# A change to a kernel

A Trainium2 kernel in raw Bass. Each change is traced through the code before it is run; then its result is given, and at the end why.

## The inputs

From the reference program:

~~~python
D_MODEL = 1024
BATCH = 1
SEQ = 512
DEPTH = 2
CHUNK = 64
D_FF = 2816
FFN_RES = 0.5
D_CONV = D_MODEL // 2
CONV_A_WIDTH = 31
N_HEADS_B = 8
HEAD_DIM = 64
D_ATTN = N_HEADS_B * HEAD_DIM
Q_BLOCK = 128
CONV_C_WIDTH = 3
D_SHORT = D_MODEL
N_EVEN = (DEPTH + 1) // 2
N_ODD = DEPTH // 2
D_IN_EVEN = 2 * D_CONV + 3 * D_ATTN + N_HEADS_B
D_IN_ODD = 3 * D_SHORT
EPS = 1e-6
kernel_name = "hybrid_conformer_fox_shortconv_trunk"
_drawn_inputs = setup_inputs
def setup_inputs(seed: int = 0) -> dict:
    key = jax.random.key(seed)
    ks = iter(jax.random.split(key, 32))
    f32 = jnp.float32
    def nrm(shape, fan_in):
        return jax.random.normal(next(ks), shape, f32) * (fan_in ** -0.5)
    def gain(shape):
        return 1.0 + 0.02 * jax.random.normal(next(ks), shape, f32)
    return {
        "x": jax.random.normal(next(ks), (BATCH, SEQ, D_MODEL), f32),
        "ffn1_norm": gain((DEPTH, D_MODEL)),
        "ffn1_w_gate": nrm((DEPTH, D_MODEL, D_FF), D_MODEL),
        "ffn1_w_up": nrm((DEPTH, D_MODEL, D_FF), D_MODEL),
        "ffn1_w_down": nrm((DEPTH, D_FF, D_MODEL), D_FF),
        "mix_norm": gain((DEPTH, D_MODEL)),
        "ffn2_norm": gain((DEPTH, D_MODEL)),
        "ffn2_w_gate": nrm((DEPTH, D_MODEL, D_FF), D_MODEL),
        "ffn2_w_up": nrm((DEPTH, D_MODEL, D_FF), D_MODEL),
        "ffn2_w_down": nrm((DEPTH, D_FF, D_MODEL), D_FF),
        "ev_w_in": nrm((N_EVEN, D_MODEL, D_IN_EVEN), D_MODEL),
        "ev_b_f": jax.random.uniform(next(ks), (N_EVEN, N_HEADS_B), f32, 1.0, 5.0),
        "ev_conv_w": nrm((N_EVEN, CONV_A_WIDTH, D_CONV), CONV_A_WIDTH),
        "ev_conv_b": 0.01 * jax.random.normal(next(ks), (N_EVEN, D_CONV), f32),
        "ev_conv_norm": gain((N_EVEN, D_CONV)),
        "ev_q_norm": gain((N_EVEN, HEAD_DIM)),
        "ev_k_norm": gain((N_EVEN, HEAD_DIM)),
        "ev_w_out": nrm((N_EVEN, D_CONV + D_ATTN, D_MODEL), D_CONV + D_ATTN),
        "od_w_in": nrm((N_ODD, D_MODEL, D_IN_ODD), D_MODEL),
        "od_conv_w": nrm((N_ODD, CONV_C_WIDTH, D_SHORT), CONV_C_WIDTH),
        "od_w_out": nrm((N_ODD, D_SHORT, D_MODEL), D_SHORT),
    }
def setup_inputs(seed=0):
    import zlib
    import numpy as np
    out = dict(_drawn_inputs(seed))
    spreads = {}
    factors = {'ffn1_norm': 3.495,
     'ffn2_norm': 4.824,
     'ev_conv_b': 5.274,
     'ev_conv_norm': 4.657,
     'ev_q_norm': 8.0,
     'ev_k_norm': 8.0}
    for name, (base, spread) in spreads.items():
        noise = np.random.default_rng([zlib.crc32(name.encode()), seed]).standard_normal(out[name].shape)
        drawn = base * np.exp(spread * noise) if base else spread * noise
        out[name] = __import__('jax').numpy.asarray(drawn.astype(out[name].dtype))
    for name, factor in factors.items():
        out[name] = (out[name] * factor).astype(out[name].dtype)
    return out
~~~

## The kernel

This version passes the check below. Parts that the changes do not touch are left out, as marked.

~~~python
import math
from contextlib import ExitStack
import concourse.bass as bass
from concourse import mybir
P = 128
BANKS = 8
EPS = 1e-6
MASKED = -1.0e30
class Phase:
    def __init__(self, kind, units, row_tiles, **more):
        self.kind, self.units, self.row_tiles = kind, units, row_tiles
        self.groups = units // 4
        self.norm = more.get("norm")
        self.next_norm = more.get("next_norm")
        self.gate = more.get("gate")
        self.source = more.get("source")
        self.weights = more.get("weights")
        self.factor = more.get("factor", 1.0)
        self.next = None
def plan(phases):
    unit = pair = gate_act = h = 0
    for n, ph in enumerate(phases):
# ... lines 23 to 33 left out
def trunk(nc, t_in, out):
    f32, f32r = mybir.dt.float32, mybir.dt.float32r
    ACT, ALU, AX = mybir.ActivationFunctionType, mybir.AluOpType, mybir.AxisListType
    x_in = t_in["x"]
    _, S, D = x_in.shape
    FF = t_in["ffn1_w_gate"].shape[2]
    CONV = t_in["ev_conv_w"].shape[2]
    TAPS = t_in["ev_conv_w"].shape[1]
    TAPS_C = t_in["od_conv_w"].shape[1]
    HEADS = t_in["ev_b_f"].shape[1]
    HD = t_in["ev_q_norm"].shape[1]
    ATT = HEADS * HD
    KD, KF, TB = D // P, FF // P, S // P
    CB, AB = CONV // P, ATT // P
    HALF = KF // 2
    QK = 2 * AB
    w = {k: v[0] if v.shape[0] == 1 else v for k, v in t_in.items() if k.startswith(("ev_w", "od_w"))}
    def swiglu(name, layer, norm, next_norm):
        return [
            Phase("pair", 2 * KF, KD, norm=norm, gate="silu",
                  weights=(t_in[name + "_w_gate"][layer], 0, t_in[name + "_w_up"][layer], 0)),
            Phase("resid", 2 * KD, HALF, next_norm=next_norm, source="h", factor=0.5,
                  weights=t_in[name + "_w_down"][layer]),
        ]
# ... lines 58 to 71 left out
    A_GATE, QKP, VP, A_OUT = phases[2], phases[3], phases[4], phases[5]
    LAST = phases[-1]
    TOTAL = LAST.unit0 + LAST.units
    base = -(-nc.sbuf_base // 64) * 64
    end = [base]
    def room(nbytes):
        at = end[0]
        end[0] += -(-nbytes // 32) * 32
        return at
    def at(name, shape, dt, offset):
        return nc.alloc_sbuf_tensor_at(name, shape, dt, offset=offset)
    def own(name, shape, dt=f32):
        return at(name, shape, dt, room(4 * math.prod(shape[1:])))
    ROW = 4 * S
    SLOT = P * HALF
    x = own("x", [P, KD, S])
    XG = room(2 * KD * ROW)
    xg_hi, xg_lo = at("xg_hi", [P, KD, S], f32r, XG), at("xg_lo", [P, KD, S], f32r, XG + KD * ROW)
    H = room(2 * KF * ROW)
# ... lines 91 to 94 left out
    GATE, ACTED, SCALED, HID = room(2 * ROW), room(2 * ROW), room(ROW), room(ROW)
# ... lines 96 to 102 left out
    WIDE = 2 * P
    ident, ones = own("ident", [P, P]), own("ones", [P, P])
    ident_r, mask_r = own("ident_r", [P, P], f32r), own("mask_r", [P, P + WIDE], f32r)
    GAINS = 6 * KD
    GAIN_COL = [(n % 3 * 2 + n // 3) * KD for n in range(6)]
    FIRST = 2 * KD
    V_CB, V_CN, V_OD = GAINS, GAINS + CB, GAINS + 2 * CB
    V_Q = V_OD + TAPS_C * KD
    NVEC = V_Q + 2
    vec = own("vec", [P, NVEC])
    conv_w = own("conv_w", [P, TAPS * CB])
    qk_gain = own("qk_gain", [P, 2])
    head_sel = own("head_sel", [P, QK, 2 * HEADS])
# ... lines 116 to 124 left out
    vec_rows = at("vec_rows", [NVEC - FIRST, P], f32, H + TB * D * 4 + 4 * P)
    conv_rows = at("conv_rows", [TAPS * CB, P], f32, H + TB * D * 4 + 8 * P)
    q_hi, q_lo = at("q_hi", [P, AB, S], f32r, H), at("q_lo", [P, AB, S], f32r, H + AB * ROW)
    k_hi, k_lo = at("k_hi", [P, AB, S], f32r, H + 2 * AB * ROW), at("k_lo", [P, AB, S], f32r, H + 3 * AB * ROW)
    VAT = H + 4 * AB * ROW
    v_hi, v_lo = at("v_hi", [P, TB, ATT], f32r, VAT), at("v_lo", [P, TB, ATT], f32r, VAT + TB * ATT * 4)
    wf_hi, wf_lo = at("wf_hi", [P, KD, P], f32r, VAT), at("wf_lo", [P, KD, P], f32r, VAT + KD * P * 4)
    CAT = VAT + 2 * TB * ATT * 4
# ... lines 133 to 135 left out
    AIN = CAT + 2 * KD * ROW
    a_in = at("a_in", [P, CB, S], f32, AIN)
    assert AIN + CB * ROW <= H + 2 * KF * ROW
    a_mean, a_root = at("a_mean", [P, S], f32, ACTED), at("a_root", [P, S], f32, ACTED + ROW)
    a_rough, a_corr = at("a_rough", [P, S], f32, SCALED), at("a_corr", [P, S], f32, HID)
    a_nrm = at("a_nrm", [P, 2, S], f32, ACTED)
    a_act = [at(f"a_act{b}", [P, S], f32, off)
             for b, off in enumerate((SCALED, HID, AIN + 2 * ROW, AIN + 3 * ROW))]
    assert HID == SCALED + ROW
    NORM_AT = H + (AB + 2) * ROW
    h_rough, h_corr = at("h_rough", [2 * HEADS, S], f32, NORM_AT), at("h_corr", [2 * HEADS, S], f32, NORM_AT + ROW)
    h_mean, h_root = (at(name, [2 * HEADS, S], f32, H + (2 * AB + 2 + n) * ROW)
                      for n, name in enumerate(("h_mean", "h_root")))
    head_rstd = at("head_rstd", [2 * HEADS, S], f32, H + (4 * AB - 1) * ROW)
    head_fan = at("head_fan", [2 * HEADS, QK, P], f32, SCALED)
    qk_nrm = at("qk_nrm", [P, 2, S], f32, ACTED)
    lf = [at(f"lf{i}", [HEADS, S], f32, H + (AB + i) * ROW) for i in range(4)]
    NPROD = 4
    tap_prod = at("tap_prod", [P, NPROD, S], f32, CAT + CB * ROW)
    CP = P
    row_sel = at("row_sel", [CP, HEADS, P], f32r, GATE)
    cum_r, ncum_r = at("cum_r", [CP, S], f32r, AIN), at("ncum_r", [CP, S], f32r, AIN + ROW)
    NPR = 4
    probs = at("probs", [P, NPR, S], f32, CAT + KD * ROW)
    pt_hi = [at(f"pt_hi{i}", [P, TB, S], f32r, XG + 2 * i * TB * ROW) for i in range(2)]
    pt_lo = [at(f"pt_lo{i}", [P, TB, S], f32r, XG + (2 * i + 1) * TB * ROW) for i in range(2)]
    y_hi, y_lo = at("y_hi", [P, KD, S], f32r, H), at("y_lo", [P, KD, S], f32r, H + KD * ROW)
    c_in = at("c_in", [P, KD, S], f32, H + 2 * KD * ROW)
    c_out = at("c_out", [P, KD, S], f32, H + 3 * KD * ROW)
    fin = at("fin", [P, 2, S], f32, XG)
    out_rows = at("out_rows", [P, 2, TB, P], f32, XG + 2 * ROW)
    assert end[0] <= nc.sbuf_top, (end[0], nc.sbuf_top)
    DVE_TILES, ACT_TILES = list(range(1, CB - 1)), [0, CB - 1]
    TAPS_A, TAPS_QK = [0, 7, 9, 7], [3, 5, 5, 5, 4, 0, 5, 3]
    TAPS_LEFT = TAPS * len(DVE_TILES) - sum(TAPS_A) - sum(TAPS_QK)
    ACT_TAPS_A, ACT_TAPS_QK = [0, 6, 7, 7], [3, 1, 4, 4, 4, 4, 4, 4]
    ACT_TAPS_V = TAPS * len(ACT_TILES) - sum(ACT_TAPS_A) - sum(ACT_TAPS_QK)
    SCALE_LAG, TURN_LAG = 2, 4
    PV_LAG, OUT_LAG = TURN_LAG + 1, TURN_LAG + 1 + TB
    Q_ORDER = [3, 0, 2, 1]
    STEPS = HEADS * TB + OUT_LAG
    TAPS_T = [3] * (TAPS_LEFT // 3) + [TAPS_LEFT % 3]
    NEXT_SPLIT = 16
    A_SUM = len(TAPS_T) + 2
    A_ROOT = A_SUM + 1
    A_SCALE = A_ROOT + TB
    A_NRM = [A_SCALE + n for n in (3, 4, 6, 7)]
    A_SILU = [A_NRM[1] + 1, A_NRM[3] + 1]
    HEAD_ORDER = [half * AB + j for j in range(AB) for half in range(2)]
    CUM_AT = 6
    V_FANS = [(0, 2), (0, 3), (2, 1), (2, 3), (3, 1), (3, 3)]
    SRC = {"h": (h_hi, h_lo), "cat": (cat_hi, cat_lo), "y": (y_hi, y_lo)}
    def raws(ap):
        return ap.bitcast(f32)
    with ExitStack() as ctx:
        bank = [ctx.enter_context(nc.psum_tensor(f"bank{i}", [P, S], f32)) for i in range(BANKS)]
        def sem(name):
            return ctx.enter_context(nc.semaphore(name))
        x_arrived = [sem(f"x_arrived{i}") for i in range(4)]
        first_arrived, first_turned, first_ready = sem("first_arrived"), sem("first_turned"), sem("first_ready")
        tap_made, tap_added = sem("tap_made"), sem("tap_added")
        vec_arrived, conv_arrived, wf_arrived = sem("vec_arrived"), sem("conv_arrived"), sem("wf_arrived")
        w_arrived = [sem(f"w_arrived{i}") for i in range(4)]
# ... lines 199 to 220 left out
        qk_out, qk_sq, qk_sum = sem("qk_out"), sem("qk_sq"), sem("qk_sum")
        qk_mean, qk_root, qk_rstd, qk_fanned = sem("qk_mean"), sem("qk_root"), sem("qk_rstd"), sem("qk_fanned")
        qk_scaled, qkhi_ready, qklo_ready = sem("qk_scaled"), sem("qkhi_ready"), sem("qklo_ready")
        vhi_ready, vlo_ready = sem("vhi_ready"), sem("vlo_ready")
# ... lines 225 to 238 left out
        def unit_view(ph, tensor, slot):
            if ph.kind == "v":
                return tensor[:, slot, 0:2 * ATT].rearrange("p (k n) -> p k n", k=2)
            return tensor[:, slot, 0:ph.row_tiles * P].rearrange("p (k n) -> p k n", k=ph.row_tiles)
        @block.sync
        def _(sp):
# ... lines 245 to 267 left out
            QD = D // len(x_arrived)
# ... lines 269 to 283 left out
        def _(pool):
# ... lines 285 to 301 left out
            def add_squares(norm):
                if norm:
                    pool.wait_ge(ssq_done, norm)
                    pool.memset(sq_sum[:, :], 0.0).then_inc(sq_cleared, 1)
                pool.wait_ge(sq_cleared, norm + 1)
                with pool.Fori(0, KD // 2) as g:
                    for half in range(2):
                        pool.wait_ge(sq_ready, g * 2 + (KD * norm + half + 1))
                        pool.tensor_tensor(sq_sum[:, :], sq_sum[:, :], sq[:, half, :], ALU.add)\
                            .then_inc(sq_added, 1)
                        pool.wait_ge(sq_added, g * 2 + (KD * norm + half + 1))
            pool_taps = [0]
            def add_taps(n):
                for m in range(pool_taps[0], min(pool_taps[0] + n, TAPS * len(ACT_TILES))):
                    b, shift = ACT_TILES[m // TAPS], m % TAPS
                    if shift == 0:
                        continue
                    p = m - m // TAPS - 1
                    pool.wait_ge(tap_made, m + 1)
                    if p:
                        pool.wait_ge(tap_added, p)
                    pool.tensor_tensor(conv[:, b, shift:S], conv[:, b, shift:S], tap_prod[:, p % NPROD, 0:S - shift],
                                       ALU.add).then_inc(tap_added, 1)
                pool_taps[0] += n
            def gates(ph):
                pool.wait_ge(rstd_ready, ph.norm + 1)
                n = ph.units // 2
                def one(f, par):
                    src = gate if ph.gate == "none" else acted
                    if ph.gate == "none":
                        pool.wait_ge(gate_scaled, f + (ph.pair0 + 1))
                    else:
                        pool.wait_ge(gate_acted, f + (ph.act0 + 1))
                    if not isinstance(f, int) or ph.pair0 + f > 0:
                        pool.wait_ge(pair_out, f + ph.pair0)
                    pool.tensor_tensor(scaled[:, :], src[:, par, :], rstd[:, :], ALU.mult).then_inc(gate_ready, 1)
                one(0, 0)
                one(1, 1)
                if ph is A_GATE:
                    add_taps(ACT_TAPS_A[1])
                    for f in range(2, n):
                        one(f, f % 2)
                        add_taps(ACT_TAPS_A[f])
                    return
                with pool.Fori(1, n // 2) as g:
                    for par in range(2):
                        one(g * 2 + par, par)
            for ph in phases:
# ... lines 350 to 362 left out
                if ph is A_GATE:
                    pool.wait_ge(pair_out, ph.pair0 + CB)
                    pool.memset(head_fan[:, :, :], 0.0).then_inc(fan_ready, 1)
                    pool.wait_ge(fan_ready, 1)
                    view = head_fan[:, :, :].rearrange("r t (a c) -> r t a c", a=2)
                    pool.affine_select(out=view, in_=view, compare_op=ALU.not_equal, fill=1.0, base=0,
                                       pattern=[[-2, QK], [-1, 2], [0, HD]], channel_multiplier=1)\
# ... lines 370 to 378 left out
                                           channel_multiplier=1).then_inc(rsel_ready if off == CP - 32 else rsel_step, 1)
                    for n in range(QK):
                        add_taps(ACT_TAPS_QK[n])
                        if n == CUM_AT - 1:
                            pool.wait_ge(conv_done, 1)
                            pool.memset(raws(cum_r[:, :]), 0.0).then_inc(cum_cleared, 1)
                            pool.memset(raws(ncum_r[:, :]), 0.0).then_inc(cum_cleared, 1)
                if ph is VP:
                    add_taps(ACT_TAPS_V)
                    pool.wait_ge(unit_done, ph.unit0 + ph.units)
                    for pt in pt_hi + pt_lo:
                        pool.memset(raws(pt[:, TB - 1, S - WIDE:S - P]), 0.0).then_inc(pt_cleared, 1)
                    pool.wait_ge(ssq_done, 2)
                    for b in range(1, CB):
                        pool.wait_ge(a_sq, b + 1)
                        if b > 1:
                            pool.wait_ge(a_added, b - 1)
                        first = sq[:, 0, :] if b == 1 else sq_sum[:, :]
                        pool.tensor_tensor(sq_sum[:, :], first, sq[:, b % 2, :], ALU.add).then_inc(a_added, 1)
                if ph.kind == "resid" and ph.next_norm is not None:
                    if ph is A_OUT:
                        pool.wait_ge(a_sum, 1)
                    add_squares(ph.next_norm)
        @block.scalar
        def _(act):
# ... lines 404 to 423 left out
            def split_hi(ph, g, u):
                if u >= 4 and isinstance(g, int) and g == ph.groups - 1:
                    ph, g, u = ph.next, 0, u - 4
                    if ph is None:
                        return
                n = ph.row_tiles * P
                i = ph.unit0 + u if not isinstance(g, int) else ph.unit0 + u + 4 * g
                if isinstance(g, int):
                    act.wait_ge(w_arrived[u % 4], 16 * (i // 4 + 1))
                    if i >= 2:
                        act.wait_ge(unit_done, i - 1)
                else:
                    act.wait_ge(w_arrived[u % 4], g * 16 + 16 * (i // 4 + 1))
                    act.wait_ge(unit_done, g * 4 + (i - 1))
                act.activation(w_hi[:, u % 2, 0:n], raw[:, u % 4, 0:n], ACT.Copy).then_inc(whi_ready, 1)
            def new_x(j, half, norm):
                act.wait_ge(x_new, j + (KD * norm + 1))
                if not isinstance(j, int) or KD * norm + j >= 2:
                    act.wait_ge(sq_added, j + (KD * norm - 1))
                one = bass.ds(j, 1)
                act.activation(xg_hi[:, one, :], x[:, one, :], ACT.Copy, scale=vec[:, bass.ds(j + GAIN_COL[norm], 1)])\
                    .then_inc(xhi_ready, 1)
                act.activation(sq[:, half:half + 1, :], x[:, one, :], ACT.Square).then_inc(sq_ready, 1)
            def norm_root(ready, n, mean, out_root, done):
                act.wait_ge(ready, n)
                act.activation(out_root, mean, ACT.Sqrt).then_inc(done, 1)
# ... lines 450 to 477 left out
            def run_groups(ph, group):
                peeled = 2 if ph is LAST else 1
                for g in range(min(peeled, ph.groups)):
                    group(g)
                if ph.groups - 1 > peeled:
                    with act.Fori(peeled, ph.groups - 1) as g:
                        group(g)
                if ph.groups > peeled:
                    group(ph.groups - 1)
            def resid(ph):
                per_tile = 2 if ph.row_tiles == HALF else 1
                def group(g):
                    for u in range(4):
                        split_hi(ph, g, u + 2)
                        if u % per_tile == per_tile - 1 and ph.next_norm is not None:
                            j = g * (4 // per_tile) + u // per_tile
                            new_x(j, (u // per_tile) % 2, ph.next_norm)
                        if ph is LAST and u % 2 == 1:
                            send(g * 2 + u // 2 - 1, 1 - u // 2)
# ... lines 497 to 515 left out
            act_taps = [0]
            def conv_taps(n):
                for m in range(act_taps[0], min(act_taps[0] + n, TAPS * len(ACT_TILES))):
                    b, shift = ACT_TILES[m // TAPS], m % TAPS
                    k = TAPS - 1 - shift
                    wk = conv_w[:, k * CB + b:k * CB + b + 1]
                    if shift == 0:
                        act.wait_ge(pair_out, A_GATE.pair0 + b + 1)
                        act.activation(conv[:, b, :], a_in[:, b, :], ACT.Identity, scale=wk,
                                       bias=vec[:, V_CB + b:V_CB + b + 1]).then_inc(tap_made, 1)
                        continue
                    p = m - m // TAPS - 1
                    if p >= NPROD:
                        act.wait_ge(tap_added, p - NPROD + 1)
                    act.activation(tap_prod[:, p % NPROD, 0:S - shift], a_in[:, b, 0:S - shift], ACT.Copy,
                                   scale=wk).then_inc(tap_made, 1)
                act_taps[0] += n
            def qk_high(n):
                t = HEAD_ORDER[n]
                dst = q_hi if t < AB else k_hi
                act.wait_ge(qk_scaled, n + 1)
                act.activation(dst[:, t % AB, :], qk_nrm[:, n % 2, :], ACT.Copy,
                               scale=qk_gain[:, t // AB:t // AB + 1]).then_inc(qkhi_ready, 1)
            def norm_squares(b, n):
                if n >= 2:
                    act.wait_ge(a_added, 1)
                act.activation(sq[:, n % 2, :], conv[:, b, :], ACT.Square).then_inc(a_sq, 1)
            def conv_silu(b):
                act.wait_ge(a_scaled, b + 1)
                act.activation(a_act[b][:, :], a_nrm[:, b % 2, :], ACT.Silu,
                               scale=vec[:, V_CN + b:V_CN + b + 1]).then_inc(a_acted, 1)
                act.wait_ge(a_acted, b + 1)
                act.activation(cat_hi[:, b, :], a_act[b][:, :], ACT.Copy).then_inc(ahi_ready, 1)
            def attention(ph):
                for t in range(STEPS):
                    if NEXT_SPLIT <= t < NEXT_SPLIT + 2:
                        split_hi(ph, 0, 4 + t - NEXT_SPLIT)
                    if t < HEADS * TB:
                        n = (Q_ORDER[t % TB] + 1) * P
                        act.wait_ge(max_ready, t + 1)
                        if t >= NPR:
                            act.wait_ge(probs_turned, t - NPR + 1)
                        act.activation(probs[:, t % NPR, 0:n], bank[t % 3][:, 0:n], ACT.Exp,
                                       bias=neg_max[:, t:t + 1], accum_out=row_sum[:, t:t + 1]).then_inc(exp_done, 1)
                    if 0 <= t - TURN_LAG < HEADS * TB:
                        tt = t - TURN_LAG
                        h, qb = tt // TB, Q_ORDER[tt % TB]
                        act.wait_ge(probs_turned, tt + 1)
                        if h >= 2:
                            act.wait_ge(pv_done, h - 1)
                        act.activation(pt_hi[h % 2][:, 0:qb + 1, qb * P:(qb + 1) * P],
                                       bank[4 + tt % 2][:, 0:(qb + 1) * P].rearrange("p (k q) -> p k q", q=P),
                                       ACT.Copy).then_inc(pthi_ready, 1)
                    if t >= TB - 1 + OUT_LAG and (t - (TB - 1) - OUT_LAG) % TB == 0:
                        h = (t - (TB - 1) - OUT_LAG) // TB
                        p0 = (h % 2) * HD
                        act.wait_ge(pv_done, h + 1)
                        act.activation(cat_hi[p0:p0 + HD, CB + h // 2, :], bank[6 + h % 2][p0:p0 + HD, :], ACT.Copy)\
                            .then_inc(ohi_ready, 1)
                    if t == 0:
                        act.wait_ge(tap_added, TAPS - 1)
                        norm_squares(0, 0)
                        act.wait_ge(conv_done, 1)
                        norm_squares(1, 1)
                    if t == len(TAPS_T):
                        act.wait_ge(conv_done, 2)
                        norm_squares(2, 2)
                    if t == A_SUM - 1:
                        act.wait_ge(tap_added, 2 * (TAPS - 1))
                        norm_squares(3, 3)
                    if t == A_ROOT:
                        norm_root(am_ready, 1, a_mean[:, :], a_root[:, :], ar_ready)
                    if t in A_SILU:
                        for b in range(CB // 2):
                            conv_silu(A_SILU.index(t) * (CB // 2) + b)
            act.wait_ge(consts_ready, 3)
            act.activation(ident_r[:, :], ident[:, :], ACT.Copy).then_inc(identr_ready, 1)
# ... lines 593 to 600 left out
            for ph in phases:
# ... lines 602 to 610 left out
                elif ph.kind == "qk":
# ... lines 612 to 615 left out
                    for i in range(ph.units):
                        if i == AB + 1:
                            norm_root(qk_mean, 1, h_mean[:, :], h_root[:, :], qk_root)
                        split_hi(ph, i // 4, i % 4 + 2)
                        act.wait_ge(qk_out, i + 1)
# ... lines 621 to 625 left out
                            act.activation(lf[2][:, :], lf[1][:, :], ACT.Exp, scale=-1.0).then_inc(lf_exp, 1)
                            act.wait_ge(lf_exp, 1)
                            act.activation(lf[3][:, :], lf[2][:, :], ACT.Ln, bias=1.0).then_inc(lf_log, 1)
                        if i == CUM_AT:
                            act.wait_ge(cum_ready, 1)
                            act.wait_ge(cum_cleared, 2)
                            for r in range(0, CP, HD):
                                act.activation(cum_r[r:r + HEADS, :], cum[:, :], ACT.Copy).then_inc(cumhi_ready, 1)
                                act.activation(ncum_r[r:r + HEADS, :], cum[:, :], ACT.Copy, scale=-1.0)\
                                    .then_inc(cumhi_ready, 1)
                        conv_taps(ACT_TAPS_QK[i])
                elif ph.kind == "v":
                    act.wait_ge(qgain_ready, 2)
                    qk_high(0)
                    qk_high(1)
                    norm_root(qk_mean, 2, h_mean[:, :], h_root[:, :], qk_root)
                    split_hi(ph, 0, 2)
                    qk_high(2)
                    qk_high(3)
                    conv_taps(ACT_TAPS_V // 2)
                    split_hi(ph, 0, 3)
                    conv_taps(ACT_TAPS_V - ACT_TAPS_V // 2)
                    for n in range(AB, QK - 1):
                        qk_high(n)
                    act.wait_ge(unit_done, ph.unit0 + ph.units)
                    act.wait_ge(col_ready, 1)
                    for tb in range(TB):
                        act.activation(v_hi[:, tb, :], bank[tb][:, :], ACT.Copy, scale=rstd_col[:, tb:tb + 1])\
                            .then_inc(vhi_ready, 1)
                    qk_high(QK - 1)
                    attention(ph)
        @block.vector
        def _(dve):
            links = [0]
            def link(instruction):
                links[0] += 1
                instruction.then_inc(step, 1)
                dve.wait_ge(step, links[0])
            def run_groups(ph, group):
                group(0)
                if ph.groups > 2:
                    with dve.Fori(1, ph.groups - 1) as g:
                        group(g)
                if ph.groups > 1:
                    group(ph.groups - 1)
            def split_lo(ph, g, u):
                if u >= 4 and isinstance(g, int) and g == ph.groups - 1:
                    ph, g, u = ph.next, 0, u - 4
                    if ph is None:
                        return
                n = ph.row_tiles * P
                dve.wait_ge(whi_ready, g * 4 + (ph.unit0 + u + 1))
                dve.tensor_tensor(w_lo[:, u % 2, 0:n], raw[:, u % 4, 0:n], raws(w_hi[:, u % 2, 0:n]), ALU.subtract)\
                    .then_inc(wlo_ready, 1)
            def xg_low(j, norm):
                dve.wait_ge(xhi_ready, j + (KD * norm + 1))
                one = bass.ds(j, 1)
                dve.scalar_tensor_tensor(xg_lo[:, one, :], x[:, one, :], vec[:, bass.ds(j + GAIN_COL[norm], 1)],
                                         raws(xg_hi[:, one, :]), ALU.mult, ALU.subtract).then_inc(xlo_ready, 1)
            def invert(mean, rough_, corr_, out_):
                link(dve.tensor_tensor(corr_, rough_, rough_, ALU.mult))
                link(dve.scalar_tensor_tensor(corr_, corr_, -0.5, mean, ALU.mult, ALU.mult))
                return dve.scalar_tensor_tensor(out_, corr_, 1.5, rough_, ALU.add, ALU.mult)
            taps = [0]
            def conv_taps(n):
                for _ in range(n):
                    b, k = DVE_TILES[taps[0] // TAPS], TAPS - 1 - taps[0] % TAPS
                    wk = conv_w[:, k * CB + b:k * CB + b + 1]
                    shift = TAPS - 1 - k
                    if shift == 0:
                        dve.wait_ge(pair_out, A_GATE.pair0 + b + 1)
                        op = dve.tensor_scalar(conv[:, b, :], a_in[:, b, :], wk, vec[:, V_CB + b:V_CB + b + 1],
                                               ALU.mult, ALU.add)
                    else:
                        op = dve.scalar_tensor_tensor(conv[:, b, shift:S], a_in[:, b, 0:S - shift], wk,
                                                      conv[:, b, shift:S], ALU.mult, ALU.add)
                    if k == 0:
                        op.then_inc(conv_done, 1)
                    else:
                        link(op)
                    taps[0] += 1
            def pair(ph):
                def group(g):
                    first = isinstance(g, int) and g == 0
                    for u in range(4):
# ... lines 711 to 719 left out
                        if first and u == 3 and ph is phases[0]:
                            dve.wait_ge(vec_turned, 2)
                            dve.tensor_copy(vec[:, FIRST:NVEC], bank[7][:, 0:NVEC - FIRST]).then_inc(vec_ready, 1)
                            dve.tensor_copy(conv_w[:, :], bank[7][:, P:P + TAPS * CB]).then_inc(vec_ready, 1)
                        if first and u == 0:
                            dve.wait_ge(ssq_done, ph.norm + 1)
# ... lines 726 to 729 left out
                            split_lo(ph, g, 3)
                            invert(mean_sq[:, :], rough[:, :], corr[:, :], rstd[:, :]).then_inc(rstd_ready, 1)
                            dve.wait_ge(rstd_ready, ph.norm + 1)
                        dve.wait_ge(unit_done, g * 4 + (ph.unit0 + u + 1))
# ... lines 734 to 787 left out
            def qk_low(n):
                t = HEAD_ORDER[n]
                lo, hi = (q_lo, q_hi) if t < AB else (k_lo, k_hi)
                dve.wait_ge(qk_fanned, n + 1)
                dve.tensor_tensor(qk_nrm[:, n % 2, :], qk_raw[:, n, :], bank[4 + n % 2][:, :], ALU.mult)\
                    .then_inc(qk_scaled, 1)
                dve.wait_ge(qkhi_ready, n + 1)
                dve.scalar_tensor_tensor(lo[:, t % AB, :], qk_nrm[:, n % 2, :], qk_gain[:, t // AB:t // AB + 1],
                                         raws(hi[:, t % AB, :]), ALU.mult, ALU.subtract).then_inc(qklo_ready, 1)
            heads = slice(0, 2 * HEADS)
            def head_mean(n):
                dve.wait_ge(qk_sum, AB * n)
                dve.tensor_scalar(h_mean[:, :], bank[5 + n][heads, :], 1.0 / HD, EPS, ALU.mult, ALU.add)\
                    .then_inc(qk_mean, 1)
            def head_invert(n):
                dve.wait_ge(qk_root, n)
                link(dve.reciprocal(h_rough[:, :], h_root[:, :]))
                if n > 1:
                    dve.wait_ge(qk_fanned, AB)
                invert(h_mean[:, :], h_rough[:, :], h_corr[:, :], head_rstd[:, :]).then_inc(qk_rstd, 1)
            def conv_norm(t):
                if t == A_SUM:
                    dve.wait_ge(a_sum, 1)
                    dve.tensor_scalar(a_mean[:, :], bank[3][:, :], 1.0 / CONV, EPS, ALU.mult, ALU.add)\
                        .then_inc(am_ready, 1)
                if A_ROOT <= t < A_ROOT + TB:
                    dve.wait_ge(ar_ready, 1)
                    part = slice((t - A_ROOT) * P, (t - A_ROOT + 1) * P)
                    link(dve.reciprocal(a_rough[:, part], a_root[:, part]))
                if t == A_SCALE:
                    link(dve.tensor_tensor(a_corr[:, :], a_rough[:, :], a_rough[:, :], ALU.mult))
                if t == A_SCALE + 1:
                    link(dve.scalar_tensor_tensor(a_corr[:, :], a_corr[:, :], -0.5, a_mean[:, :], ALU.mult, ALU.mult))
                if t == A_SCALE + 2:
                    link(dve.scalar_tensor_tensor(rstd[:, :], a_corr[:, :], 1.5, a_rough[:, :], ALU.add, ALU.mult))
                if t in A_NRM:
                    b = A_NRM.index(t)
                    if b >= 2:
                        dve.wait_ge(a_acted, b - 1)
                    dve.tensor_tensor(a_nrm[:, b % 2, :], conv[:, b, :], rstd[:, :], ALU.mult).then_inc(a_scaled, 1)
            def attention(ph):
                qk_low(0)
                qk_low(1)
                head_mean(2)
                split_lo(ph, 0, 2)
                qk_low(2)
                qk_low(3)
                head_invert(2)
                dve.wait_ge(cumhi_ready, 2 * (CP // HD))
                for r in range(32, CP, HD):
                    dve.tensor_tensor(cum_r[r:r + HEADS, :], cum[:, :], raws(cum_r[0:HEADS, :]), ALU.subtract)\
                        .then_inc(cumlo_ready, 1)
                    dve.tensor_tensor(ncum_r[r:r + HEADS, :], raws(cum_r[0:HEADS, :]), cum[:, :], ALU.subtract)\
                        .then_inc(cumlo_ready, 1)
                split_lo(ph, 0, 3)
                for n in range(AB, QK - 1):
                    qk_low(n)
                for tb in range(TB):
                    dve.wait_ge(vhi_ready, tb + 1)
                    dve.scalar_tensor_tensor(v_lo[:, tb, :], bank[tb][:, :], rstd_col[:, tb:tb + 1],
                                             raws(v_hi[:, tb, :]), ALU.mult, ALU.subtract).then_inc(vlo_ready, 1)
                qk_low(QK - 1)
                for t in range(STEPS):
                    if t < HEADS * TB:
                        n = (Q_ORDER[t % TB] + 1) * P
                        dve.wait_ge(scores_done, t + 1)
                        dve.tensor_reduce(neg_max[:, t:t + 1], bank[t % 3][:, 0:n], AX.X, ALU.max, negate=True)\
                            .then_inc(max_ready, 1)
                    if 0 <= t - SCALE_LAG < HEADS * TB:
                        tt = t - SCALE_LAG
                        n = (Q_ORDER[tt % TB] + 1) * P
                        dve.wait_ge(exp_done, tt + 1)
                        link(dve.reciprocal(row_inv[:, tt:tt + 1], row_sum[:, tt:tt + 1]))
                        dve.tensor_scalar(probs[:, tt % NPR, 0:n], probs[:, tt % NPR, 0:n], row_inv[:, tt:tt + 1], None,
                                          ALU.mult).then_inc(probs_ready, 1)
                    if 0 <= t - TURN_LAG < HEADS * TB:
                        tt = t - TURN_LAG
                        h, qb = tt // TB, Q_ORDER[tt % TB]
                        dve.wait_ge(pthi_ready, tt + 1)
                        dst = (slice(None), slice(0, qb + 1), slice(qb * P, (qb + 1) * P))
                        dve.tensor_tensor(pt_lo[h % 2][dst],
                                          bank[4 + tt % 2][:, 0:(qb + 1) * P].rearrange("p (k q) -> p k q", q=P),
                                          raws(pt_hi[h % 2][dst]), ALU.subtract).then_inc(ptlo_ready, 1)
                    if t >= TB - 1 + OUT_LAG and (t - (TB - 1) - OUT_LAG) % TB == 0:
                        h = (t - (TB - 1) - OUT_LAG) // TB
                        p0 = (h % 2) * HD
                        dve.wait_ge(ohi_ready, h + 1)
                        dve.tensor_tensor(cat_lo[p0:p0 + HD, CB + h // 2, :], bank[6 + h % 2][p0:p0 + HD, :],
                                          raws(cat_hi[p0:p0 + HD, CB + h // 2, :]), ALU.subtract).then_inc(olo_ready, 1)
                    if t < len(TAPS_T):
                        conv_taps(TAPS_T[t])
                    conv_norm(t)
                    if NEXT_SPLIT <= t < NEXT_SPLIT + 2:
                        split_lo(ph, 0, 4 + t - NEXT_SPLIT)
                    if t == HEADS * TB - 1 + TURN_LAG:
                        dve.wait_ge(probs_turned, HEADS * TB)
                        dve.wait_ge(ahi_ready, CB)
                        for b in range(CB):
                            dve.tensor_tensor(cat_lo[:, b, :], a_act[b][:, :], raws(cat_hi[:, b, :]), ALU.subtract)\
                                .then_inc(alo_ready, 1)
# ... lines 888 to 945 left out
        def _(pe):
            def product(dst, a, b, start, stop):
                pe.matmul(dst, a[0], b[0], start=start, stop=False)
                pe.matmul(dst, a[0], b[1], start=False, stop=False)
                return pe.matmul(dst, a[1], b[0], start=False, stop=stop)
            def weights(ph, u):
                return [unit_view(ph, t, u % 2) for t in (w_hi, w_lo)]
            def run_groups(ph, group):
                peeled = 2 if ph is LAST else 1
                for g in range(min(peeled, ph.groups)):
                    group(g)
                if ph.groups > peeled:
                    with pe.Fori(peeled, ph.groups) as g:
                        group(g)
            def projection(ph, g, u, wait_x=False, before=None):
                if before is None:
                    pe.wait_ge(wlo_ready, g * 4 + (ph.unit0 + u + 1))
                wh, wl = weights(ph, u)
                for k in range(KD):
                    if before:
                        before(k)
                    if wait_x:
                        pe.wait_ge(xlo_ready, KD * ph.norm + k + 1)
                    last = product(bank[u][:, :], (wh[:, k, :], wl[:, k, :]), (xg_hi[:, k, :], xg_lo[:, k, :]),
                                   k == 0, k == KD - 1)
                last.then_inc(unit_done, 1)
            def pair(ph):
                def group(g):
                    first = isinstance(g, int) and g == 0
                    for u in range(4):
# ... lines 976 to 985 left out
                        if first and u == 1 and ph is phases[0]:
# ... lines 987 to 991 left out
                            pe.transpose(bank[7][:, P:P + TAPS * CB], conv_rows[:, :],
                                         ident[0:TAPS * CB, 0:TAPS * CB]).then_inc(vec_turned, 1)
                        if first and u == 0:
                            pe.wait_ge(sq_added, KD * (ph.norm + 1))
# ... lines 996 to 998 left out
            def turn_x(j):
                if j >= 2:
                    pe.wait_ge(x_new, j - 1)
                if j % (KD // len(x_arrived)) == 0:
                    pe.wait_ge(x_arrived[j // (KD // len(x_arrived))], 16)
                for tb in range(TB):
                    last = pe.transpose(bank[4 + j % 2][:, tb * P:(tb + 1) * P], x_rows[:, tb, j * P:(j + 1) * P],
                                        ident[:, :])
                last.then_inc(x_turned, 1)
            def turn_in(k):
                for j in ((0, 1, 2) if k == 0 else (k + 2,)):
                    if j < KD:
                        turn_x(j)
                if k == 0:
                    pe.wait_ge(wlo_ready, 1)
# ... lines 1014 to 1048 left out
            X_LAST = KD * 6
            def turn_out(j, half):
                pe.wait_ge(x_new, j + (X_LAST + 1))
                if not isinstance(j, int) or j >= 2:
                    pe.wait_ge(out_staged, j - 1)
                for tb in range(TB):
                    last = pe.transpose(bank[6 + half][:, tb * P:(tb + 1) * P], fin[:, half, tb * P:(tb + 1) * P],
                                        ident[:, :])
                last.then_inc(out_turned, 1)
            def attention():
                def scores(t):
                    h, qb = t // TB, Q_ORDER[t % TB]
                    n, p0, j = (qb + 1) * P, (h % 2) * HD, h // 2
                    dst, qs = bank[t % 3], slice(qb * P, (qb + 1) * P)
                    n = max(n, WIDE)
                    rows = slice(p0, p0 + HD)
                    if t >= 3:
                        pe.wait_ge(exp_done, t - 2)
                    else:
                        pe.wait_ge(vlo_ready, t + 1)
                    if t % (2 * TB) == 0:
                        pe.wait_ge(qklo_ready, 2 * (h // 2 + 1))
                    product(dst[:, 0:n], (q_hi[rows, j, qs], q_lo[rows, j, qs]),
                            (k_hi[rows, j, 0:n], k_lo[rows, j, 0:n]), True, False)
                    pe.matmul(dst[:, 0:n], row_sel[rows, h, :], ncum_r[rows, 0:n], start=False, stop=False)
                    pe.matmul(dst[:, 0:n].rearrange("p (k c) -> p k c", c=P), cum_r[rows, qs],
                              row_sel[rows, h:h + 1, :].broadcast_to([HD, n // P, P]), start=False, stop=False)
                    c0 = max(qb - 1, 0) * P
                    m0 = (qb - c0 // P) * P
                    pe.matmul(dst[:, c0:c0 + WIDE], ident_r[:, :], mask_r[:, P - m0:P - m0 + WIDE],
                              start=False, stop=True).then_inc(scores_done, 1)
                for t in range(STEPS):
                    if t < HEADS * TB:
                        scores(t)
                    if t == A_SUM:
                        pe.wait_ge(vlo_ready, TB)
                        pe.wait_ge(a_added, CB - 1)
                        pe.matmul(bank[3][:, :], ones[:, :], sq_sum[:, :], start=True, stop=True).then_inc(a_sum, 1)
                    if 0 <= t - TURN_LAG < HEADS * TB:
                        tt = t - TURN_LAG
                        pe.wait_ge(probs_ready, tt + 1)
                        if tt >= 2:
                            pe.wait_ge(ptlo_ready, tt - 1)
                        for kb in range(Q_ORDER[tt % TB] + 1):
                            last = pe.transpose(bank[4 + tt % 2][:, kb * P:(kb + 1) * P],
                                                probs[:, tt % NPR, kb * P:(kb + 1) * P], ident[:, :])
                        last.then_inc(probs_turned, 1)
                    first = TB - 1 + PV_LAG
                    if first <= t < first + HEADS * TB:
                        h, kb = (t - first) // TB, (t - first) % TB
                        if kb == 0:
                            pe.wait_ge(ptlo_ready, TB * (h + 1))
                            if h == 0:
                                pe.wait_ge(vlo_ready, TB)
                                pe.wait_ge(pt_cleared, 4)
                            if h >= 2:
                                pe.wait_ge(olo_ready, h - 1)
                        cols = slice((h // 2) * P, (h // 2 + 1) * P)
                        c0 = min(kb * P, S - WIDE)
                        last = product(bank[6 + h % 2][:, c0:S], (v_hi[:, kb, cols], v_lo[:, kb, cols]),
                                       (pt_hi[h % 2][:, kb, c0:S], pt_lo[h % 2][:, kb, c0:S]), kb == 0, kb == TB - 1)
                        if kb == TB - 1:
                            last.then_inc(pv_done, 1)
            def fan(n):
                if n == 0:
                    pe.wait_ge(fan_ready, 2)
                    pe.wait_ge(col_ready, 1)
                if n % AB == 0:
                    pe.wait_ge(qk_rstd, n // AB + 1)
                if n >= 2:
                    pe.wait_ge(qk_scaled, n - 1)
                pe.matmul(bank[4 + n % 2][:, :], head_fan[:, HEAD_ORDER[n], :], head_rstd[:, :],
                          start=True, stop=True).then_inc(qk_fanned, 1)
            def head_sum(n):
                pe.wait_ge(qk_sq, n + 1)
                pe.matmul(bank[6 + n // AB][0:2 * HEADS, :], head_sel[:, HEAD_ORDER[n], :], sq[:, n % 2, :],
                          start=n % AB == 0, stop=n % AB == AB - 1).then_inc(qk_sum, 1)
            pe.wait_ge(consts_ready, 3)
            pe.wait_ge(first_arrived, 16)
            pe.transpose(bank[7][:, 0:FIRST], first_rows[:, :], ident[0:FIRST, 0:FIRST]).then_inc(first_turned, 1)
            for ph in phases:
                if ph.kind == "pair":
                    pair(ph)
                elif ph.kind == "resid":
# ... lines 1133 to 1180 left out
_INS = ["x", "ffn1_norm", "ffn1_w_gate", "ffn1_w_up", "ffn1_w_down", "mix_norm", "ffn2_norm", "ffn2_w_gate",
        "ffn2_w_up", "ffn2_w_down", "ev_w_in", "ev_b_f", "ev_conv_w", "ev_conv_b", "ev_conv_norm", "ev_q_norm",
        "ev_k_norm", "ev_w_out", "od_w_in", "od_conv_w", "od_w_out"]
def kernel(**inputs):
# ... lines 1185 to 1189 left out
    for name in _INS:
        a = np.ascontiguousarray(inputs[name])
        arrays[f"in_{name}"] = a
        t_in[name] = nc.dram_tensor(f"in_{name}", a.shape, mybir.dt.from_np(a.dtype), kind="ExternalInput").ap()
    out = nc.dram_tensor("out", inputs["x"].shape, mybir.dt.float32, kind="ExternalOutput").ap()
# ... lines 1195 to 1197 left out
~~~

## The check

Each version is built for the chip and then run in the instruction-level simulator with its race detector on. The run must end, and the outputs must be finite and agree with the reference within bounds. A version can fail by a data race, a semaphore race, a deadlock, NaN or inf, wrong values, a read of memory that it has not written, or a refusal by the build. The simulator fills memory that was never written with NaN and refuses most reads of bytes that still belong to an earlier tile.

## Change 1, to the kernel above

~~~diff
--- before.py
+++ after.py
@@ -169,21 +169,22 @@
     TAPS_A, TAPS_QK = [0, 7, 9, 7], [3, 5, 5, 5, 4, 0, 5, 3]
     TAPS_LEFT = TAPS * len(DVE_TILES) - sum(TAPS_A) - sum(TAPS_QK)
     ACT_TAPS_A, ACT_TAPS_QK = [0, 6, 7, 7], [3, 1, 4, 4, 4, 4, 4, 4]
-    ACT_TAPS_V = TAPS * len(ACT_TILES) - sum(ACT_TAPS_A) - sum(ACT_TAPS_QK)
+    ACT_TAPS_V = 4
     SCALE_LAG, TURN_LAG = 2, 4
-    PV_LAG, OUT_LAG = TURN_LAG + 1, TURN_LAG + 1 + TB
+    PV_LAG, OUT_LAG = TURN_LAG + 2, TURN_LAG + 2 + TB
     Q_ORDER = [3, 0, 2, 1]
     STEPS = HEADS * TB + OUT_LAG
-    TAPS_T = [3] * (TAPS_LEFT // 3) + [TAPS_LEFT % 3]
+    TAPS_T = [2] * (TAPS_LEFT // 2) + [TAPS_LEFT % 2]
     NEXT_SPLIT = 16
-    A_SUM = len(TAPS_T) + 2
+    A_SUM = 10
+    assert len(TAPS_T) <= A_SUM - 3
     A_ROOT = A_SUM + 1
     A_SCALE = A_ROOT + TB
     A_NRM = [A_SCALE + n for n in (3, 4, 6, 7)]
     A_SILU = [A_NRM[1] + 1, A_NRM[3] + 1]
     HEAD_ORDER = [half * AB + j for j in range(AB) for half in range(2)]
     CUM_AT = 6
-    V_FANS = [(0, 2), (0, 3), (2, 1), (2, 3), (3, 1), (3, 3)]
+    V_FANS = [(1, 0), (1, 2), (2, 1), (2, 3), (3, 1), (3, 3)]
     SRC = {"h": (h_hi, h_lo), "cat": (cat_hi, cat_lo), "y": (y_hi, y_lo)}
     def raws(ap):
         return ap.bitcast(f32)
@@ -388,6 +389,7 @@
                     pool.wait_ge(unit_done, ph.unit0 + ph.units)
                     for pt in pt_hi + pt_lo:
                         pool.memset(raws(pt[:, TB - 1, S - WIDE:S - P]), 0.0).then_inc(pt_cleared, 1)
+                    add_taps(TAPS * len(ACT_TILES))
                     pool.wait_ge(ssq_done, 2)
                     for b in range(1, CB):
                         pool.wait_ge(a_sq, b + 1)
@@ -572,12 +574,13 @@
                         act.wait_ge(pv_done, h + 1)
                         act.activation(cat_hi[p0:p0 + HD, CB + h // 2, :], bank[6 + h % 2][p0:p0 + HD, :], ACT.Copy)\
                             .then_inc(ohi_ready, 1)
-                    if t == 0:
+                    conv_taps(2)
+                    if t == A_SUM - 3:
                         act.wait_ge(tap_added, TAPS - 1)
                         norm_squares(0, 0)
                         act.wait_ge(conv_done, 1)
                         norm_squares(1, 1)
-                    if t == len(TAPS_T):
+                    if t == A_SUM - 2:
                         act.wait_ge(conv_done, 2)
                         norm_squares(2, 2)
                     if t == A_SUM - 1:
@@ -635,16 +638,15 @@
                                     .then_inc(cumhi_ready, 1)
                         conv_taps(ACT_TAPS_QK[i])
                 elif ph.kind == "v":
+                    norm_root(qk_mean, 2, h_mean[:, :], h_root[:, :], qk_root)
                     act.wait_ge(qgain_ready, 2)
                     qk_high(0)
                     qk_high(1)
-                    norm_root(qk_mean, 2, h_mean[:, :], h_root[:, :], qk_root)
                     split_hi(ph, 0, 2)
                     qk_high(2)
                     qk_high(3)
-                    conv_taps(ACT_TAPS_V // 2)
                     split_hi(ph, 0, 3)
-                    conv_taps(ACT_TAPS_V - ACT_TAPS_V // 2)
+                    conv_taps(ACT_TAPS_V)
                     for n in range(AB, QK - 1):
                         qk_high(n)
                     act.wait_ge(unit_done, ph.unit0 + ph.units)
@@ -826,13 +828,13 @@
                         dve.wait_ge(a_acted, b - 1)
                     dve.tensor_tensor(a_nrm[:, b % 2, :], conv[:, b, :], rstd[:, :], ALU.mult).then_inc(a_scaled, 1)
             def attention(ph):
+                head_mean(2)
                 qk_low(0)
+                head_invert(2)
                 qk_low(1)
-                head_mean(2)
                 split_lo(ph, 0, 2)
                 qk_low(2)
                 qk_low(3)
-                head_invert(2)
                 dve.wait_ge(cumhi_ready, 2 * (CP // HD))
                 for r in range(32, CP, HD):
                     dve.tensor_tensor(cum_r[r:r + HEADS, :], cum[:, :], raws(cum_r[0:HEADS, :]), ALU.subtract)\
~~~

### Trace

1. The hunks, in order.
   - Constants: `ACT_TAPS_V` becomes 4. `PV_LAG`/`OUT_LAG` grow by one. `TAPS_T` goes to twos, `A_SUM` to 10 with an assert, and `V_FANS` changes its first two places.
   - Pool, `VP`: `add_taps(TAPS * len(ACT_TILES))` is added after the `pt_cleared` memsets (`tap_made`, `tap_added`, `conv`, `tap_prod`).
   - Scalar `attention`: `conv_taps(2)` on every step; the `norm_squares` triggers move to `A_SUM - 3` and `A_SUM - 2`.
   - Scalar, "v": `norm_root(qk_mean, 2, ...)` moves ahead of `qk_high(0)`; one `conv_taps` call remains.
   - Vector `attention`: `head_mean(2)` goes first and `head_invert(2)` goes between `qk_low(0)` and `qk_low(1)` (`h_mean`, `head_rstd`, `qk_scaled`, `qk_fanned`, `qk_rstd`, bank 7).

2. Constants. `TAPS` = 31 and `DVE_TILES` = [1, 2]. `TAPS_A` sums to 23 and `TAPS_QK` to 30, so `TAPS_LEFT` = 62 - 53 = 9. `TAPS_T` = [2, 2, 2, 2, 1] has length 5, and the assert reads 5 <= 7, true. `OUT_LAG` = 4 + 2 + 4 = 10 and `STEPS` = 42. Then `A_ROOT` = 11, `A_SCALE` = 15, `A_NRM` = [18, 19, 21, 22] and `A_SILU` = [20, 23].

3. Scalar taps. A gives 20, QK gives 28 and V gives 4, so 52 of 62 are made before the loop. The remaining m = 52..61 go out at t = 0..4, two each. All belong to tile 3 and read `a_in[:, 3, :]`. Does `cum_r` or `ncum_r` overwrite that row? They lie at `AIN` and `AIN + ROW`, rows 0 and 1, so no.

4. Pool taps. It reaches m = 51, waits on `unit_done` for the V units, clears the `pt` columns, then adds m = 52..61. ACT at m = 52 has p = 50 and waits `tap_added` >= 47. Pool's adds through m = 51 give 50, so this is met. ACT at m = 61 has p = 59 and waits 56, reachable from Pool's second call. ACT itself waits for the V `unit_done` before attention, so neither side waits in a ring here.

5. Does `tap_prod` (at `CAT + CB * ROW`, four rows) meet the attention output in `cat_hi[.., CB + h // 2, :]`? The first such output is at t = 3 + 10 = 13. ACT waits `tap_added, 2 * (TAPS - 1)` = 60 at t = 9. That covers Pool's last read of `tap_prod`, and it closes.

6. Squares. At t = 7 ACT waits `tap_added` 30 and `conv_done` 1; at t = 8 it waits `conv_done` 2. The DVE taps end at t = 4. `norm_squares(2, 2)` waits `a_added` >= 1. Pool's first add needs `a_sq` >= 2, already issued at t = 7, and Pool has finished its taps independently of t = 8. PE at t = 10 waits `a_added` 3, fed by the t = 9 square. No cycle.

7. PV schedule. `first` = 3 + 6 = 9, so head h uses t = 9 + 4h .. 12 + 4h and its output goes at 13 + 4h. Head 7 ends its product at t = 40 and its output is at t = 41 < 42, so nothing is cut off. For h = 2, ACT at t = 12 waits `pv_done` >= 1 before rewriting `pt_hi[0]`; PE issues that product in its own step 12, after transposing probs whose `probs_ready` was produced in DVE step 10. `olo_ready` >= 1 at t = 17 follows the DVE output of t = 13. These close.

8. Norm chain. DVE at t = 10 writes `a_mean` after `a_sum`, ACT roots it at t = 11, and DVE waits `ar_ready` at t = 11. At t = 21 DVE waits `a_acted` >= 1, supplied by ACT at t = 20. Closed.

9. Scalar "v" reorder. `norm_root(qk_mean, 2, ...)` now blocks ACT until `qk_mean` reaches 2. DVE gives that in `head_mean(2)`, which now runs before `qk_low(0)` and needs only `qk_sum` >= 8. Had DVE kept its old order, `qk_low(0)` would wait on `qkhi_ready` from a blocked ACT; the paired move avoids that. `h_mean` and `h_root` lie at H + 10 and 11 rows, which are `k_hi` rows 2 and 3, and `qk_high(0)` and `qk_high(1)` write `q_hi` row 0 and `k_hi` row 0. No overlap.

10. DVE order: `head_mean(2)`, `qk_low(0)`, `head_invert(2)`, `qk_low(1)`. Can `head_invert(2)` finish? It waits `qk_root` 2, which step 9 supplies, then has
    `if n > 1: dve.wait_ge(qk_fanned, AB)` with `AB` = 4.
    `qk_fanned` is incremented once per `fan(n)`, so four fans are needed: n = 0, 1, 2, 3.

11. `fan(n)` holds `if n >= 2: pe.wait_ge(qk_scaled, n - 1)`.
    - fan(0) and fan(1): need `qk_rstd` >= 1, from the first inversion. `qk_fanned` = 2.
    - fan(2): needs `qk_scaled` >= 1. `qk_low(0)` waits `qk_fanned` >= 1 and increments `qk_scaled` to 1. `qk_fanned` = 3.
    - fan(3): needs `qk_scaled` >= 2.
    The increment to 2 is the `.then_inc(qk_scaled, 1)` of `qk_low(1)`, which stands behind `head_invert(2)` in the DVE stream.

12. Is there another source for it? The printed increment of `qk_scaled` is only in `qk_low`, and `qk_low(1)` is called after the blocked wait. The PE call sites of `fan` are left out, but no placement helps: fan(3) carries its wait with it, and fans 4 to 7 also ask for `qk_scaled` >= 3 or more. In the old order `qk_low(0)` through `qk_low(3)` ran before `head_invert(2)`; their four fans were already done, so the wait was free. Therefore `qk_fanned` stays at 3, DVE waits for 4, and PE waits for `qk_scaled` 2.

13. Earlier `V_FANS` places only move where PE stops, inside the V projection. fan(3) at (2, 3) would stall PE, so V's `unit_done` never completes; Pool and ACT then stall too. Does a race come first? Steps 3 to 9 found no unordered access before this point. Bank 7 is read by `head_mean(2)` after `qk_sum` >= 8, so its accumulation is finished.

14. The ring DVE `qk_fanned` >= 4, PE `qk_scaled` >= 2, DVE `qk_low(1)` holds on every schedule, since an engine stream passes its waits in order. It depends on no timing. The other moves appear sound, so the forecast is a hang in the V phase.

Verdict before the run: it deadlocks (chance of passing: 3 in 100).

### Result

The version deadlocked.

~~~text
DeadlockException: Deadlock detected!
simulate(): machine quiescent with 53 timeline(s) still parked — deadlock:
  core 0 I-1007: parked on SemWait { wait: SyncWait { sync_type: semaphore, id: 107, ant_name: Some("tap_made"), wait_mode: sem_ge_imm, wait_value: Some(49), wait_reg: None }, receive_overhead_ns: 8 }
  core 0 I-1787: parked on SemWait { wait: SyncWait { sync_type: semaphore, id: 169, ant_name: Some("qk_scaled"), wait_mode: sem_ge_imm, wait_value: Some(2), wait_reg: None }, receive_overhead_ns: 8 }
  core 0 I-293: parked on SemWait { wait: SyncWait { sync_type: semaphore, id: 124, ant_name: Some("wlo_ready"), wait_mode: sem_ge_imm, wait_value: Some(79), wait_reg: None }, receive_overhead_ns: 0 }
  core 0 I-3450: parked on SemWait { wait: SyncWait { sync_type: semaphore, id: 168, ant_name: Some("qk_fanned"), wait_mode: sem_ge_imm, wait_value: Some(4), wait_reg: None }, receive_overhead_ns: 7 }
[cut]
~~~

## Trying a fix

Steps 10 to 12 found this fault. The message's `qk_fanned` 4 is the wait in `head_invert(2)`; `qk_scaled` 2 is the wait of `fan(3)`, whose increment is in `qk_low(1)`, queued behind it. `head_invert(2)` must follow `qk_low(1)`, and safest also `split_lo(ph, 0, 2)`.

~~~diff
--- before.py
+++ after.py
@@ -831,7 +831,7 @@
                 head_mean(2)
                 qk_low(0)
-                head_invert(2)
                 qk_low(1)
                 split_lo(ph, 0, 2)
+                head_invert(2)
                 qk_low(2)
                 qk_low(3)
~~~

`qk_low(1)` now brings `qk_scaled` to 2 before the `qk_fanned` wait, so `fan(3)` can run. `split_lo(ph, 0, 2)` also precedes that wait, so a fan placed inside the third V unit stays reachable. The inversion still comes before `qk_low(2)`, earlier than in the passing version, and four fans still guard `head_rstd`. The remaining risk is the left-out fan placement and the rescheduled taps, squares and PV steps, which this run never reached; their counts appear to close. Chance of passing: 85 in 100.

The patched version passed the check.

The run confirms the reordering in the simulator; the patched version was not run on a chip. It cures the ring and gives up only inverting before `qk_low(1)`. The cause's "`qk_scaled` 2 is the wait of `fan(3)`" is unproven: `qk_high(1)` waits for the same value, and I-1787, between ids that fit Pool and Vector, is likely Scalar's. Placing `split_lo(ph, 0, 2)` first allows for left-out fan sites; whether that was needed is untested.

## Why change 1 failed

A wait cannot be met when an increment that it counts depends on an instruction behind it in the same stream. In the passing order `qk_low(3)` had already waited for four fans, so the guard that keeps the single `head_rstd` from being overwritten under fans 0 to 3 was free. The code decides the case. The Trainium skill's page on debugging hangs lists unsatisfiable semaphore waits as a cause, so a chip would hang too (not run).

The trace in hindsight. The forecast was right, and steps 10 to 12 decided it. Step 13 is right that V's `unit_done` never completes: `split_lo(ph, 0, 2)` also stands behind the blocked wait. It is false in making that the reason why "Pool and ACT then stall too". Scalar stops in `qk_high(1)` and Pool at the first V tap, both before their V `unit_done` waits. Its "fan(3) at (2, 3)" rests on left-out call sites and a guess. The Tensor side of step 14's ring is proved as a dependency; where Tensor was parked is not shown. So step 12 proves only that `qk_fanned` cannot pass 3: its "stays at 3" and "PE waits for `qk_scaled` 2" need Tensor to reach `fan(2)` and `fan(3)`, whose call sites are left out. The patched version keeps the other moves, which settles the doubts of steps 3 to 9 for the simulator.

To carry over. When a call that reuses a single buffer is moved earlier in an engine's stream, recount its guard wait: list every increment up to the awaited value and check that none depends on an instruction now behind the wait.
